# Two layers of recurrent, attention and state-space mixers with routed experts

A Trainium2 kernel in raw Bass, and a series of changes to it. Each change is traced through the code, then its result is given.

The kernel runs L = 2 layers over 256 tokens, with `xres` holding the residual stream and each engine executing its own program inside one `nc.Block()`. In each layer the sync engine streams projection and expert weights into `ring`, the pool engine loads `gain` and the small weights, and the tensor, scalar and vector engines compute norms, three kinds of mixer, the output product and a router. The experts run as `NG` = 8 group slots (`G`) and then `n_u` overflow units (`U`): each gathers tokens with a one-hot product, applies gate, up and down weights, and adds the result back to `xres`. Semaphores whose counts grow over the whole run order the engines, with thresholds computed from the layer, slot and unit indices. `gain` lies on `av` and `dec` lies on `conv`, so several waits also protect reused memory.

## The inputs

The reference program's inputs, by name, type and shape:

~~~text
x: float32 [1, 256, 1024]
norm1_g: float32 [2, 1024]
w_in: float32 [2, 1024, 2824]
m_bias_i: float32 [2, 4]
m_bias_f: float32 [2, 4]
m_conv_w: float32 [2, 4, 512]
m_conv_b: float32 [2, 512]
m_out_g: float32 [2, 4, 64]
a_q_g: float32 [2, 64]
a_k_g: float32 [2, 64]
a_out_g: float32 [2, 8, 64]
s_a_re: float32 [2, 16, 64]
s_a_im: float32 [2, 16, 64]
s_b_re: float32 [2, 16, 64, 16]
s_b_im: float32 [2, 16, 64, 16]
s_c_re: float32 [2, 16, 16, 64]
s_c_im: float32 [2, 16, 16, 64]
s_d: float32 [2, 16, 16]
s_log_dt: float32 [2, 16]
s_glu_w: float32 [2, 256, 256]
s_glu_b: float32 [2, 256]
s_out_g: float32 [2, 16, 16]
w_out: float32 [2, 1024, 1024]
norm2_g: float32 [2, 1024]
r_group_w: float32 [2, 1024, 4]
r_group_b: float32 [2, 4]
r_expert_w: float32 [2, 1024, 32]
r_expert_b: float32 [2, 32]
e_w_gate: float32 [2, 32, 1024, 512]
e_w_up: float32 [2, 32, 1024, 512]
e_w_down: float32 [2, 32, 512, 1024]
~~~

## The kernel

This version passes the check below. Parts that the changes do not touch are left out, as marked.

~~~python
from contextlib import ExitStack
import numpy as np
import concourse.bass as bass
from concourse import mybir
L = 2
T = 256
D = 1024
P = 128
NT = T // P
KD = D // P
DIN = 2824
MH, AH, HD = 4, 8, 64
SG, SH, SS = 16, 16, 64
ST = SG * SS // P
NE, DE = 32, 512
KF = DE // P
EG = 4
CAP = P // EG
NG = NE // EG
MAXU = 16
EPS = 1e-6
BIG = 1e6
NEG = -1e30
TURN = 6.283185
ROUND = 12582912.0
GRID = 3072.0
# ... lines 27 to 29 left out
ALU = mybir.AluOpType
ACT = mybir.ActivationFunctionType
X = mybir.AxisListType.X
C_IDENT = 0
C_MQK = 128
C_BEFORE = 256
C_ONES = 384
C_BLK = 512
C_CMASK = 640
C_T = 768
C_COS = C_T + T
C_SIN = C_COS + NT * 8
C_SEL = C_SIN + NT * 8
C_GID = C_SEL + MH * P
C_P = C_GID + NE
C_EPS = C_P + 1
C_MHALF = C_EPS + 1
NC = C_MHALF + 2
R_CW, R_CB, R_MG, R_AG, R_SG, R_SD, R_GB, R_LR, R_LI, R_DT = 0, 16, 20, 22, 26, 28, 30, 32, 40, 48
NR = 56
# ... lines 50 to 71 left out
def build(nc, out, consts, x, norm1_g, w_in, m_bias_i, m_bias_f, m_conv_w, m_conv_b, m_out_g, a_q_g, a_k_g, a_out_g,
          s_a_re, s_a_im, s_b_re, s_b_im, s_c_re, s_c_im, s_d, s_log_dt, s_glu_w, s_glu_b, s_out_g, w_out, norm2_g,
          r_group_w, r_group_b, r_expert_w, r_expert_b, e_w_gate, e_w_up, e_w_down):
    with ExitStack() as ctx:
        def sb(name, shape, dt=F32):
            return ctx.enter_context(nc.sbuf_tensor(name, shape, dt))
        def sem(name):
            return ctx.enter_context(nc.semaphore(name))
        ring = sb("ring", [P, 3, 8192])
        flat = ring[:, :, :].rearrange("p q n -> p (q n)")
        cst = sb("cst", [P, NC])
        xres = sb("xres", [P, NT, D])
        xs = sb("xs", [P, NT, D])
        hT = sb("hT", [P, KD, T])
# ... lines 86 to 98 left out
        scr = sb("scr", [P, 1024])
        conv = sb("conv", [P, 4, T + 3])
        qkm = sb("qkm", [P, 4, T])
        vm = sb("vm", [P, NT, T])
# ... lines 103 to 109 left out
        ctl = sb("ctl", [1, 2 + MAXU], I32)
        before = sb("before", [1, 2])
        idx = sb("idx", [P, 2, NT, 8], U32)
        gain = av[:, :, :].rearrange("p a n -> p (a n)")
        bmat = bc[:, 0, :, :].rearrange("p r (i h) -> p r i h", h=SH)
        cmat = bc[:, 1, :, :].rearrange("p r (c s) -> p r c s", s=SS)
        pm = xs[:, 1, 0:384]
        dec = conv[:, :, :].rearrange("p c n -> p (c n)")[:, 0:768].rearrange("p (b n) -> p b n", b=2)
        rnd = xs[:, 0, :].rearrange("p (i t) -> p i t", t=T)
        bu = xs[:, 0, :].rearrange("p (b c t) -> p b c t", b=2, c=2)
# ... lines 120 to 124 left out
        Y = qkT[:, 1, :, :].rearrange("p a t -> p (a t)")
# ... lines 126 to 134 left out
        PS = ctx.enter_context(nc.psum_tensor("PS", [P, 8, 512], F32))
        ident = cst[:, C_IDENT:C_IDENT + P]
        ones = cst[:, C_ONES:C_ONES + P]
        eps = cst[:, C_EPS:C_EPS + 1]
        s_cst = sem("constants_in")
        s_x = sem("x_in")
        s_gain = sem("gain_in")
        s_par = sem("small_weights_in")
        NPAR = 23
        s_win = [sem(f"w_in_{c}") for c in range(6)]
        s_wo = sem("w_out_in")
        s_q = [sem(f"quarter_in_{q}") for q in range(3)]
        s_ow = [sem(f"unit_weights_in_{c}") for c in range(3)]
        s_pj = sem("projected")
        s_sub = sem("sub_used")
        s_ou = [sem(f"unit_weights_used_{c}") for c in range(3)]
        s_ss = sem("square_sums")
        s_rs = sem("row_scales")
# ... lines 153 to 155 left out
        s_hTa = sem("hT_by_scalar")
        s_dr = sem("log_steps_spread")
        s_pcp = sem("columns_turned")
        s_pc = sem("columns_ready")
        s_cm = sem("C_masked")
        s_cTp = sem("C_turned")
        s_cT = sem("CT_ready")
        s_bb = sem("B_discrete")
# ... lines 164 to 172 left out
        s_cv = sem("conv_filled")
        s_cvz = sem("conv_zeros")
        s_cy = sem("conv_done")
        s_ce = sem("conv_exp")
# ... lines 177 to 182 left out
        s_gl = sem("gate_log")
        s_gm = sem("gate_rows")
        s_gTp = sem("gates_turned")
        s_gT = sem("gates_token_major")
# ... lines 187 to 206 left out
        s_pT = sem("a_probsT_ready")
        s_pv = sem("a_values")
        s_osq = sem("a_squares")
        s_ors = sem("a_scales")
# ... lines 211 to 228 left out
        s_mixs = sem("s_mixed")
        s_op = sem("out_product")
        s_x1 = sem("x_after_mixers")
        s_rp = sem("router_logits")
# ... lines 233 to 239 left out
        s_eup = sem("unit_experts_row")
        s_ctl = sem("units_ready")
        s_xf = sem("x_final")
        s_out = sem("stored")
        s_b0 = sem("before_zero")
        class Slots:
            def __init__(self, k, used):
                self.gate, self.up, self.down = used
                self.hit = sem(f"{k}_hits_ready")
                self.gath = sem(f"{k}_gathered")
                self.wt = sem(f"{k}_hits_turned")
                self.wpt = sem(f"{k}_hitsT_ready")
                self.xte = sem(f"{k}_xT_ready")
                self.eg = sem(f"{k}_gate_exp")
                self.h = sem(f"{k}_h_ready")
                self.hps = sem(f"{k}_h_turned")
                self.hte = sem(f"{k}_hT_ready")
                self.ys = sem(f"{k}_y_copied")
                self.comb = sem(f"{k}_combined")
        G = Slots("g", [(s_sub, 6, 2), (s_sub, 6, 4), (s_sub, 6, 6)])
        U = Slots("u", [(s, 1, 2) for s in s_ou])
        def wait_product(eng, product, n):
            s, per, c = product
            eng.wait_ge(s, n * per + c)
        def sc(o, n=ST):
            return small[:, o:o + n]
        ss, rs = sc(0, 2), sc(2, 2)
        mag, phih, phil, dtc, fr, fi, den, t0, t1 = (sc(8 + 8 * i) for i in range(9))
        emt = small[:, 80:88].rearrange("p (j h) -> p j h", j=NT)
        aT = small[:, 88:104].rearrange("p (j w h) -> p j w h", j=NT, w=2)
        mden = small[:, 104:112].rearrange("p (j h) -> p j h", j=NT)
        mss = small[:, 112:120].rearrange("p (j h) -> p j h", j=NT)
# ... lines 272 to 305 left out
        win_v = w_in.rearrange("l (p k) n -> l p k n", k=KD)
        wo_v = w_out.rearrange("l (k p) n -> l p k n", p=P)
        we_v = [w.rearrange("l e (p k) f -> (l e) p (k f)", p=P) for w in (e_w_gate, e_w_up, e_w_down)]
        CH = [[(2568, 256), (1024, 8)], [(0, 512)], [(512, 512)], [(1032, 512)], [(1544, 512)], [(2056, 512)]]
        def wchunk(c):
            w = sum(n for _, n in CH[c])
            return flat[:, 4096 * c:4096 * c + KD * w].rearrange("p (k n) -> p k n", k=KD)
        wout = ring[:, 0, :].rearrange("p (k n) -> p k n", k=KD)
        def at(ap, l):
            return ap[bass.ds(l, 1)]
        block = ctx.enter_context(nc.Block())
        def wait_apart(eng, s, value):
            value = eng.to_reg(value)
            eng.wait_ge(s_cst, 16)
            eng.wait_ge(s, value)
        def unit(u):
            if u < 2:
                return 0, P, range(u, AH, 2)
            h0 = (0, 4, 1, 5)[u - 2]
            return 1, T, range(h0, h0 + 3, 2)
        @block.sync
        def _(sp):
            def load_sub(kind, half, quarter, e0):
                src = we_v[kind][bass.ds(e0, EG), :, half * 2048:half * 2048 + 2048].rearrange("e p n -> p e n")
                sp.dma_start(ring[:, quarter, :].rearrange("p (e n) -> p e n", e=EG), src).then_inc(s_q[quarter], 16)
            sp.dma_start(xres[:, :, :], x_v).then_inc(s_x, 16)
            with sp.Fori(0, L) as l:
                for c in range(6):
                    a = 0
                    for i, (c0, n) in enumerate(CH[c]):
                        sp.dma_start(wchunk(c)[:, :, a:a + n],
                                     at(win_v, l)[0, :, :, c0:c0 + n]).then_inc(s_win[c], 16)
                        a += n
                wait_apart(sp, s_pj, 12 * l + 4)
                sp.dma_start(wout, at(wo_v, l)[0]).then_inc(s_wo, 16)
                wait_apart(sp, s_pj, 12 * l + 8)
                load_sub(0, 0, 1, l * NE)
                wait_apart(sp, s_pj, 12 * l + 12)
                load_sub(0, 1, 2, l * NE)
                wait_apart(sp, s_op, 2 * l + 2)
                load_sub(1, 0, 0, l * NE)
                with sp.Fori(0, NG - 1) as g:
                    for q in range(3, 9):
                        wait_apart(sp, s_sub, l * (6 * NG) + g * 6 + (q - 2))
                        load_sub(q % 6 // 2, q % 2, (q + 1) % 3, l * NE + g * EG + (EG if q >= 6 else 0))
                for q in range(3, 6):
                    wait_apart(sp, s_sub, l * (6 * NG) + (6 * (NG - 1) + q - 2))
                    load_sub(q // 2, q % 2, (q + 1) % 3, l * NE + (NG - 1) * EG)
                wait_apart(sp, s_ctl, l + 1)
                n_u = sp.value_load(ctl[0:1, 0:1], min_val=1, max_val=MAXU - 1)
                u_0 = sp.value_load(ctl[0:1, 1:2], min_val=0, max_val=L * (MAXU - 1))
                wait_apart(sp, s_sub, (l + 1) * (6 * NG))
                with sp.Fori(0, n_u) as u:
                    e = sp.value_load(ctl[0:1, bass.ds(u + 2, 1)], min_val=0, max_val=NE - 1)
                    for kind in range(3):
                        wait_apart(sp, s_ou[kind], u_0 + u + 1)
                        sp.dma_start(flat[:, 4096 * kind:4096 * kind + 4096],
                                     we_v[kind][bass.ds(l * NE + e, 1)][0]).then_inc(s_ow[kind], 16)
                wait_apart(sp, s_ou[2], u_0 + n_u + 1)
            sp.wait_ge(s_xf, L + 1)
            sp.dma_start(out_v, xres[:, :, :]).then_inc(s_out, 16)
            sp.wait_ge(s_out, 16)
        @block.gpsimd
        def _(pool):
            pool.dma_start(cst[:, :], consts).then_inc(s_cst, 16)
            def load_gain(g, l):
                pool.dma_start(gain, at(g, l)[0:1, :].broadcast_to([P, D])).then_inc(s_gain, 16)
            def rsqrt_rows(n):
                pool.wait_ge(s_ss, n + 1)
                pool.tensor_tensor(rs, ss, cst[:, C_MHALF:C_MHALF + 2], ALU.pow).then_inc(s_rs, 1)
            with pool.Fori(0, L) as l:
                wait_apart(pool, s_xf, l + 1)
                load_gain(norm1_g, l)
                n = 0
                def par(dst, src):
                    nonlocal n
                    n += 1
                    pool.dma_start(dst, src).then_inc(s_par, 16)
                def row(r, src, k):
                    par(rows[r:r + k, :], src)
                row(R_LR, at(s_a_re, l).rearrange("l (i a) s -> (l i) (a s)", a=2), ST)
                row(R_LI, at(s_a_im, l).rearrange("l (i a) s -> (l i) (a s)", a=2), ST)
                par(ldt[:, 0:2], at(s_log_dt, l).rearrange("l (i a) -> (l i) a", a=2))
# ... lines 389 to 406 left out
                par(rb[:, 4:36], at(r_expert_b, l).broadcast_to([P, NE]))
                assert n == NPAR, n
                pool.wait_ge(s_cst, 16)
                rsqrt_rows(2 * l)
                pool.wait_ge(s_phi, l + 1)
# ... lines 412 to 436 left out
                def turn_in(i):
                    b = i % 2
                    pool.wait_ge(s_bu, ST * l + (i + 1))
                    if i >= 2:
                        pool.wait_ge(s_xr, ST * l + (i - 1))
                    pool.tensor_tensor(ptmp[:, 0, :], tab[:, 0, i, :], bu[:, b, 1, :], ALU.mult)
                    pool.tensor_tensor(ptmp[:, 1, :], tab[:, 1, i, :], bu[:, b, 0, :], ALU.mult)
                    pool.drain()
                    pool.tensor_tensor(zz[:, b, 1, :], ptmp[:, 0, :], ptmp[:, 1, :], ALU.subtract).then_inc(s_wi, 1)
                    pool.drain()
                def turn_out(i):
                    b = i % 2
                    pool.wait_ge(s_zi, ST * l + (i + 1))
                    pool.tensor_tensor(ptmp[:, 0, :], tab[:, 1, i, :], zz[:, b, 0, :], ALU.mult)
                    pool.tensor_tensor(ptmp[:, 1, :], tab[:, 0, i, :], zz[:, b, 1, :], ALU.mult)
                    pool.drain()
                    pool.tensor_tensor(bu[:, b, 1, :], ptmp[:, 0, :], ptmp[:, 1, :], ALU.add).then_inc(s_xi, 1)
                    pool.drain()
                pool.wait_ge(s_tab, 2 * l + 1)
                turn_in(0)
                for i in range(ST):
                    if i + 1 == ST // 2:
                        pool.wait_ge(s_tab, 2 * l + 2)
                    if i + 1 < ST:
                        turn_in(i + 1)
                    turn_out(i)
                wait_apart(pool, s_pv, 6 * l + 6)
                load_gain(norm2_g, l)
                rsqrt_rows(2 * l + 1)
        @block.scalar
        def _(act):
            def slots(S, n):
                act.wait_ge(S.gath, n + 1)
                act.copy(xTe, PS[:, 0:2, :].rearrange("p b n -> p (b n)")).then_inc(S.xte, 1)
                wait_product(act, S.gate, n)
                act.activation(es, PS[:, 2, :], ACT.Exp, scale=-1.0).then_inc(S.eg, 1)
                act.wait_ge(S.hps, n + 1)
                act.copy(hTe, PS[:, 4, :]).then_inc(S.hte, 1)
                wait_product(act, S.down, n)
                act.copy(Y, PS[:, 6:8, :].rearrange("p b n -> p (b n)")).then_inc(S.ys, 1)
            def half_turned(n, j):
                for b in (1, 3):
                    act.wait_ge(s_xT, 8 * n + 4 * j + b + 1)
                    act.copy(hT[:, 2 * b:2 * b + 2, :].rearrange("p k t -> p (k t)"), PS[:, b, :]).then_inc(s_hTa, 1)
            act.wait_ge(s_cst, 16)
            with act.Fori(0, L) as l:
                half_turned(l, 0)
                act.wait_ge(s_pc, l + 1)
                act.activation(dtc, pc[:, R_DT:R_DT + ST], ACT.Exp).then_inc(s_dt, 1)
                act.wait_ge(s_lr, l + 1)
                act.activation(mag, t0, ACT.Exp).then_inc(s_mag, 1)
                act.wait_ge(s_pj, 12 * l + 1)
                act.copy(uT[:, :, :].rearrange("p a n -> p (a n)"), PS[:, 0, :]).then_inc(s_uT, 1)
                act.wait_ge(s_cvz, l + 1)
                for c in range(2):
                    act.wait_ge(s_pj, 12 * l + (3 + c))
                    act.copy(conv[:, 2 * c:2 * c + 2, 3:T + 3],
                             PS[:, 2 + c, :].rearrange("p (a t) -> p a t", a=2)).then_inc(s_cv, 1)
                act.wait_ge(s_cTp, l + 1)
                act.copy(cT[:, :, :].rearrange("p a n -> p (a n)"), PS[:, 5, :]).then_inc(s_cT, 1)
                act.wait_ge(s_gf, l + 1)
                act.activation(gr[:, 2, :], gr[:, 1, :], ACT.Exp)
                act.drain()
                act.activation(gr[:, 2, :], gr[:, 2, :], ACT.Ln, bias=1.0).then_inc(s_gl, 1)
                for j in range(NT):
                    act.wait_ge(s_pj, 12 * l + (5 + j))
                    act.copy(vm[:, j, :], PS[:, j, 0:256]).then_inc(s_vm, 1)
                    act.activation(so[:, j, :], PS[:, j, 256:512], ACT.Exp, scale=-1.0).then_inc(s_oe, 1)
# ... lines 505 to 507 left out
                for a in range(2):
                    for j in range(NT):
                        act.wait_ge(s_pj, 12 * l + (7 + 2 * a + j))
                        act.copy(qk[:, j, a, :], PS[:, 2 * (1 - a) + j, :]).then_inc(s_aq, 1)
                act.wait_ge(s_gT, l + 1)
# ... lines 513 to 520 left out
                for j in range(NT):
                    act.wait_ge(s_pj, 12 * l + (11 + j))
                    act.copy(av[:, j, :], PS[:, 2 + j, :]).then_inc(s_av, 1)
                def rms(out_, in_, w):
                    act.activation(out_, in_, ACT.Ln, bias=eps, scale=1.0 / w)
                    act.drain()
                    return act.activation(out_, out_, ACT.Exp, scale=-0.5)
# ... lines 528 to 538 left out
                def copy_bu(i):
                    act.wait_ge(s_bup, ST * l + (i + 1))
                    if i >= 2:
                        act.wait_ge(s_y, ST * l + (i - 1))
                    act.copy(bu[:, i % 2, :, :].rearrange("p c t -> p (c t)"), PS[:, 6, :]).then_inc(s_bu, 1)
# ... lines 544 to 569 left out
                act.wait_ge(s_ym, l + 1)
                act.activation(scr[:, 512:1024], PS[:, 7, :], ACT.Ln, bias=eps)
                act.drain()
                act.activation(scr[:, 512:1024], scr[:, 512:1024], ACT.Exp, scale=-0.5).then_inc(s_yr, 1)
                half_turned(l, 1)
                act.wait_ge(s_rg, l + 1)
                act.activation(pex, pex, ACT.Exp).then_inc(s_rge, 1)
                act.wait_ge(s_rv, l + 1)
                act.activation(dif, dif, ACT.Exp).then_inc(s_rve, 1)
                with act.Fori(0, NG) as g:
                    slots(G, l * NG + g)
                wait_apart(act, s_ctl, l + 1)
                n_u = act.value_load(ctl[0:1, 0:1], min_val=1, max_val=MAXU - 1)
                u_0 = act.value_load(ctl[0:1, 1:2], min_val=0, max_val=L * (MAXU - 1))
                with act.Fori(0, n_u) as u:
                    slots(U, u_0 + u)
        @block.vector
        def _(dve):
            V = nc.vector
            V.memset(conv[:, :, 0:3], 0.0).then_inc(s_cvz, 1)
            V.memset(before[:, :], 0.0).then_inc(s_xf, 1)
            V.drain()
            def norm_rows(n, l, gi):
                for j in range(NT):
                    V.tensor_tensor_reduce(xs[:, j, :], xres[:, j, :], xres[:, j, :], 1.0, 0.0, ALU.mult, ALU.add,
                                           ss[:, j:j + 1])
                V.drain()
                V.tensor_scalar(ss, ss, 1.0 / D, EPS, ALU.mult, ALU.add).then_inc(s_ss, 1)
                dve.wait_ge(s_rs, 2 * l + (gi + 1))
                dve.wait_ge(s_gain, 32 * l + (16 * gi + 16))
                for j in range(NT):
                    last = V.scalar_tensor_tensor(xs[:, j, :], xres[:, j, :], rs[:, j:j + 1], gain, ALU.mult, ALU.mult)
                last.then_inc(s_xs, 1)
                for b in (0, 2):
                    dve.wait_ge(s_xT, 8 * l + (4 * gi + b + 1))
                    V.tensor_copy(hT[:, 2 * b:2 * b + 2, :].rearrange("p k t -> p (k t)"), PS[:, b, :]).then_inc(s_hTv, 1)
            def slots(S, n, s):
                iota = cst[:, C_T:C_T + P]
                for j in range(NT):
                    V.tensor_scalar(hit[:, 0, j, :], iota, s[:, j, 0:1], None, ALU.is_equal)
                    V.tensor_scalar(hitw[:, j, :], iota, s[:, j, 0:1], wgt[:, j, 0:1], ALU.is_equal, ALU.mult)
                    V.tensor_scalar(hit2[:, j, :], iota, s[:, j, 1:2], wgt[:, j, 1:2], ALU.is_equal, ALU.mult)
                V.drain()
                for j in range(NT):
                    V.tensor_tensor(hitw[:, j, :], hitw[:, j, :], hit2[:, j, :], ALU.add)
                    last = V.scalar_tensor_tensor(hit[:, 0, j, :], iota, s[:, j, 1:2], hit[:, 0, j, :], ALU.is_equal,
                                                  ALU.add)
                last.then_inc(S.hit, 1)
                V.drain()
                V.tensor_scalar(s, s, -float(P), None, ALU.add)
                dve.wait_ge(S.wt, n + 1)
                V.tensor_copy(hitT.rearrange("p j t -> p (j t)"), PS[:, 5, 0:256]).then_inc(S.wpt, 1)
                dve.wait_ge(S.eg, n + 1)
                V.tensor_scalar(es, es, 1.0, None, ALU.add)
                V.drain()
                V.reciprocal(es, es)
                V.drain()
                V.tensor_tensor(es, es, PS[:, 2, :], ALU.mult)
                V.drain()
                wait_product(dve, S.up, n)
                V.tensor_tensor(hx, es, PS[:, 3, :], ALU.mult).then_inc(S.h, 1)
                dve.wait_ge(S.comb, n + 1)
                for j in range(NT):
                    V.tensor_tensor(xres[:, j, :], xres[:, j, :], PS[:, 2 * j:2 * j + 2, :].rearrange("p b n -> p (b n)"),
                                    ALU.add)
                V.drain()
            def bcast(ap, n):
                return ap.unsqueeze(len(ap.shape)).broadcast_to(list(ap.shape) + [n])
            dve.wait_ge(s_cst, 16)
            dve.wait_ge(s_x, 16)
            with dve.Fori(0, L) as l:
                dve.wait_ge(s_par, l * (16 * NPAR) + 16 * NPAR)
                V.tensor_copy(ldt[:, 2:2 + P].rearrange("i (a s) -> i a s", a=2),
                              ldt[:, 0:2].unsqueeze(2).broadcast_to([ST, 2, SS])).then_inc(s_dr, 1)
                norm_rows(2 * l, l, 0)
                dve.wait_ge(s_pcp, l + 1)
                V.tensor_copy(pc[:, :], PS[:, 4, 0:NR]).then_inc(s_pc, 1)
                V.drain()
                cm = scr[:, 0:512].rearrange("p (r c a s) -> p r c a s", r=2, c=2, a=2)
# ... lines 649 to 669 left out
                V.tensor_tensor(phil, t1, phih, ALU.subtract).then_inc(s_phi, 1)
                dve.wait_ge(s_pj, 12 * l + 2)
                gf, gn, gl, gB, ga, gM = (gr[:, i, :] for i in range(6))
                V.tensor_scalar(gf, PS[0:MH, 1, 256:512], bi[:, 1:2], None, ALU.add)
                V.tensor_scalar(ga, PS[0:MH, 1, 0:256], bi[:, 0:1], None, ALU.add)
                V.drain()
                V.scalar_tensor_tensor(gn, gf, -1.0, gf, ALU.mult, ALU.min).then_inc(s_gf, 1)
                for c in range(4):
                    if c % 2 == 0:
                        dve.wait_ge(s_cv, 2 * l + (c // 2 + 1))
                    V.tensor_scalar(qkm[:, c, :], conv[:, c, 0:T], pc[:, R_CW + c:R_CW + c + 1],
                                    pc[:, R_CB + c:R_CB + c + 1], ALU.mult, ALU.add)
                for k in range(1, 4):
                    V.drain()
                    if k == 3:
                        dve.wait_ge(s_cTp, l + 1)
                    for c in range(4):
                        last = V.scalar_tensor_tensor(qkm[:, c, :], conv[:, c, k:k + T],
                                                      pc[:, R_CW + 4 * k + c:R_CW + 4 * k + c + 1], qkm[:, c, :],
                                                      ALU.mult, ALU.add)
                last.then_inc(s_cy, 1)
                dve.wait_ge(s_gl, l + 1)
                V.scalar_tensor_tensor(gf, gf, 0.0, gl, ALU.min, ALU.subtract)
                V.drain()
                V.tensor_tensor_scan(gB, cst[0:MH, C_ONES:C_ONES + 1].broadcast_to([MH, T]), gf, 0.0, ALU.mult, ALU.add)
                V.drain()
                V.tensor_tensor(ga, ga, gB, ALU.subtract)
# ... lines 697 to 699 left out
                V.scalar_tensor_tensor(gB, gB, -1.0, gM, ALU.mult, ALU.subtract)
                V.tensor_scalar(gM, gM, -1.0, None, ALU.mult).then_inc(s_gm, 1)
                dve.wait_ge(s_ce, l + 1)
                qf = qkm[:, :, :].rearrange("p c t -> p (c t)")
# ... lines 704 to 721 left out
                last.then_inc(s_qn, 1)
                dve.wait_ge(s_gTp, l + 1)
                V.tensor_copy(aT.rearrange("p j w h -> p (j w h)"), PS[:, 4, 0:16]).then_inc(s_gT, 1)
                for h in range(MH):
                    dve.wait_ge(s_de, MH * l + (h + 1))
                    dve.wait_ge(s_sp, MH * l + (h + 1))
                    if h >= 1:
                        dve.wait_ge(s_np, MH * l + h)
                    V.scalar_tensor_tensor(pm, PS[:, 5, 0:384], 0.125, dec[:, h % 2, :], ALU.mult,
                                           ALU.mult).then_inc(s_pm, 1)
                dve.wait_ge(s_np, MH * l + MH)
                V.memset(conv[:, :, 0:3], 0.0).then_inc(s_cvz, 1)
                dve.wait_ge(s_fl, l + 1)
                V.tensor_copy(mden, PS[:, 5, 384:392].rearrange("p (j h) -> p j h", j=NT))
                V.drain()
                V.scalar_tensor_tensor(mden, mden, -1.0, mden, ALU.mult, ALU.max)
                V.drain()
                V.tensor_tensor(mden, mden, emt, ALU.max)
                V.drain()
                V.reciprocal(mden, mden)
                V.drain()
                hm = qkm[:, 0:2, :].rearrange("p c (h d) -> p c h d", h=MH)
                V.tensor_tensor(hm, PS[:, 7, :].rearrange("p (j h d) -> p j h d", j=NT, h=MH), bcast(mden, HD), ALU.mult)
# ... lines 745 to 778 left out
                def mix_m():
                    dve.wait_ge(s_hmT, l + 1)
                    for c in range(2):
                        last = V.tensor_scalar(mixT[:, c, :], PS[:, 7, T * c:T * c + T], pc[:, R_MG + c:R_MG + c + 1],
                                               None, ALU.mult)
                    last.then_inc(s_mixm, 1)
                va, vb = scr[:, 0:256], scr[:, 256:512]
                def turn_in(i):
                    b = i % 2
                    dve.wait_ge(s_bu, ST * l + (i + 1))
                    if i >= 2:
                        dve.wait_ge(s_xi, ST * l + (i - 1))
                    V.tensor_tensor(va, tab[:, 0, i, :], bu[:, b, 0, :], ALU.mult)
                    V.tensor_tensor(vb, tab[:, 1, i, :], bu[:, b, 1, :], ALU.mult)
                    V.drain()
                    V.tensor_tensor(zz[:, b, 0, :], va, vb, ALU.add)
                    V.drain()
                    V.tensor_tensor_scan(zz[:, b, 0, :], mag[:, i:i + 1].broadcast_to([P, T]), zz[:, b, 0, :], 0.0,
                                         ALU.mult, ALU.add)
                def turn_out(i):
                    b = i % 2
                    dve.wait_ge(s_wi, ST * l + (i + 1))
                    V.tensor_tensor_scan(zz[:, b, 1, :], mag[:, i:i + 1].broadcast_to([P, T]), zz[:, b, 1, :], 0.0,
                                         ALU.mult, ALU.add).then_inc(s_zi, 1)
                    V.drain()
                    V.tensor_tensor(va, tab[:, 0, i, :], zz[:, b, 0, :], ALU.mult)
                    V.tensor_tensor(vb, tab[:, 1, i, :], zz[:, b, 1, :], ALU.mult)
                    V.drain()
                    V.tensor_tensor(bu[:, b, 0, :], va, vb, ALU.subtract).then_inc(s_xr, 1)
                    V.drain()
                def maxima(u):
                    j, w, hs = unit(u)
                    m = amx[:, j, hs.start:hs.stop:2]
                    dve.wait_ge(s_as, 6 * l + (u + 1))
                    V.tensor_reduce(m, PS[:, u % 2, :].rearrange("p (h k) -> p h k", k=w), X, ALU.max)
                    V.drain()
                    V.tensor_scalar(m, m, -0.125, None, ALU.mult).then_inc(s_mx, 1)
                def turned(u):
                    dve.wait_ge(s_pTp, 6 * l + (u + 1))
                    if u >= 2:
                        dve.wait_ge(s_pv, 6 * l + (u - 1))
                    V.tensor_copy(probT[:, u % 2, :], PS[:, 2 + u % 2, :]).then_inc(s_pT, 1)
                def heads(j):
                    dve.wait_ge(s_pv, 6 * l + (2 if j == 0 else 6))
                    dve.wait_ge(s_pr, 6 * l + (2 if j == 0 else 6))
                    V.reciprocal(ars[:, j, :], ars[:, j, :])
# ... lines 825 to 938 left out
                for j in range(NT):
                    dve.wait_ge(s_op, 2 * l + (j + 1))
                    V.tensor_tensor(xres[:, j, :], xres[:, j, :],
                                    PS[:, 2 * j:2 * j + 2, :].rearrange("p b n -> p (b n)"), ALU.add)
                V.drain()
# ... lines 944 to 1022 left out
                V.tensor_scalar(su, su, -(float(CAP) + BIG), None, ALU.add)
                V.tensor_scalar(one1, uend[0:1, NE - 1:NE], 1.0, None, ALU.max)
                V.drain()
                V.tensor_copy(ctl[:, 0:1], one1)
                V.tensor_copy(ctl[:, 1:2], before[:, 0:1])
                V.drain()
                V.tensor_tensor(before[:, 0:1], before[:, 0:1], one1, ALU.add)
                dve.wait_ge(s_eup, l + 1)
                V.tensor_copy(ctl[:, 2:2 + MAXU], PS[0:1, 1, 128:128 + MAXU]).then_inc(s_ctl, 1)
                with dve.Fori(0, NG) as g:
                    slots(G, l * NG + g, sg)
                wait_apart(dve, s_ctl, l + 1)
                n_u = dve.value_load(ctl[0:1, 0:1], min_val=1, max_val=MAXU - 1)
                u_0 = dve.value_load(ctl[0:1, 1:2], min_val=0, max_val=L * (MAXU - 1))
                with dve.Fori(0, n_u) as u:
                    slots(U, u_0 + u, su)
                V.tensor_copy(before[:, 1:2], one1).then_inc(s_xf, 1)
        @block.tensor
        def _(pe):
            def turn_xs(l, gi):
                pe.wait_ge(s_xs, 2 * l + (gi + 1))
                for k in range(KD):
                    for j in range(NT):
                        o = (k % 2) * T + j * P
                        last = pe.transpose(PS[:, k // 2, o:o + P], xs[:, j, k::KD], ident)
                    if k % 2:
                        last.then_inc(s_xT, 1)
                pe.wait_ge(s_hTv, 4 * l + (2 * gi + 2))
                pe.wait_ge(s_hTa, 4 * l + (2 * gi + 2))
            def slots(S, n, strips):
                pe.wait_ge(S.hit, n + 1)
                for k in range(KD):
                    for j in range(NT):
                        last = pe.matmul(PS[:, k // 4, P * (k % 4):P * (k % 4) + P], xs[:, j, k::KD], hit[:, 0, j, :],
                                         start=j == 0, stop=j == NT - 1)
                last.then_inc(S.gath, 1)
                for j in range(NT):
                    last = pe.transpose(PS[:, 5, P * j:P * j + P], hitw[:, j, :], ident)
                last.then_inc(S.wt, 1)
                pe.wait_ge(S.xte, n + 1)
                m = P // strips
                for kind, bank in ((0, 2), (1, 3)):
                    for k in range(KD):
                        arrived(n, kind, k, KD)
                        for j in range(strips):
                            last = pe.matmul(PS[m * j:m * j + m, bank, :], xTe[:, P * k + m * j:P * k + m * j + m],
                                             weight(kind, j, k, 0), start=k == 0, stop=k == KD - 1)
                        used(last, kind, k, KD)
                pe.wait_ge(S.h, n + 1)
                for c in range(KF):
                    last = pe.transpose(PS[:, 4, P * c:P * c + P], hx[:, c::KF], ident)
                last.then_inc(S.hps, 1)
                pe.wait_ge(S.hte, n + 1)
                for c in range(KF):
                    arrived(n, 2, c, KF)
                    for n2 in range(2):
                        for j in range(strips):
                            last = pe.matmul(PS[m * j:m * j + m, 6 + n2, :], hTe[:, P * c + m * j:P * c + m * j + m],
                                             weight(2, j, c, n2), start=c == 0, stop=c == KF - 1)
                    used(last, 2, c, KF)
                pe.wait_ge(S.ys, n + 1)
                pe.wait_ge(S.wpt, n + 1)
                for j in range(NT):
                    for n2 in range(2):
                        last = pe.matmul(PS[:, 2 * j + n2, :], hitT[:, j, :], Y[:, 512 * n2:512 * n2 + 512],
                                         start=True, stop=True)
                last.then_inc(S.comb, 1)
            def quarter(kind, k, n):
                q = 2 * kind + 2 * k // n
                return (q + 1) % 3, q // 3
            def group_arrived(n, kind, k, nk):
                if k % (nk // 2) == 0:
                    r, i = quarter(kind, k, nk)
                    pe.wait_ge(s_q[r], n * 32 + (16 * i + 16))
            def group_weight(kind, j, k, n2):
                nk = KD if kind < 2 else KF
                w = D * DE // P // nk
                o = 2048 * j + w * (k % (nk // 2)) + 512 * n2
                return ring[:, quarter(kind, k, nk)[0], o:o + 512]
            def group_used(last, kind, k, nk):
                if k % (nk // 2) == nk // 2 - 1:
                    last.then_inc(s_sub, 1)
            def unit_arrived(n, kind, k, nk):
                if k == 0:
                    pe.wait_ge(s_ow[kind], n * 16 + 16)
            def unit_weight(kind, j, k, n2):
                o = 4096 * kind + (512 * k if kind < 2 else 1024 * k + 512 * n2)
                return flat[:, o:o + 512]
            def unit_used(last, kind, k, nk):
                if k == nk - 1:
                    last.then_inc(s_ou[kind], 1)
            for s in s_ou:
                pe.sem_inc(s, 1)
            pe.wait_ge(s_cst, 16)
            with pe.Fori(0, L) as l:
                wait_apart(pe, s_par, l * (16 * NPAR) + 16 * NPAR)
                pe.transpose(PS[:, 4, 0:R_DT], rows[:, :], ident[0:R_DT, 0:R_DT])
                wait_apart(pe, s_dr, l + 1)
                pe.transpose(PS[:, 4, R_DT:NR], ldt[:, 2:2 + P], ident[0:ST, 0:ST]).then_inc(s_pcp, 1)
                turn_xs(l, 0)
                def by_feature(job, bank, half, c, col, m, o=0):
                    for k in range(KD):
                        last = pe.matmul(PS[o:o + m, bank, T * half:T * half + T], wchunk(c)[:, k, col:col + m],
                                         hT[:, k, :], start=k == 0, stop=k == KD - 1)
                    if job:
                        last.then_inc(s_pj, 1)
                def by_token(j, bank, c):
                    for k in range(KD):
                        last = pe.matmul(PS[:, bank, :], hT[:, k, P * j:P * j + P], wchunk(c)[:, k, 0:512],
                                         start=k == 0, stop=k == KD - 1)
                    last.then_inc(s_pj, 1)
                pe.wait_ge(s_win[0], 32 * l + 32)
                by_feature(0, 0, 0, 0, 0, P)
# ... lines 1136 to 1142 left out
                for i in range(4):
                    last = pe.transpose(PS[:, 5, P * i:P * i + P], scr[:, P * i:P * i + P], ident)
                last.then_inc(s_cTp, 1)
                pe.wait_ge(s_win[2], 16 * l + 16)
                pe.wait_ge(s_uT, l + 1)
                by_token(0, 0, 2)
                pe.wait_ge(s_gf, l + 1)
                by_token(1, 1, 2)
                pe.wait_ge(s_win[3], 16 * l + 16)
                for j in range(NT):
                    pe.wait_ge(s_cv, 2 * l + (j + 1))
                    by_token(j, 2 + j, 3)
                wait_apart(pe, s_gm, l + 1)
                for j in range(NT):
                    for w, r in enumerate((4, 3)):
                        o = 8 * j + 4 * w
                        last = pe.transpose(PS[:, 4, o:o + MH], gr[:, r, P * j:P * j + P], ident[0:MH, 0:MH])
                last.then_inc(s_gTp, 1)
                pe.wait_ge(s_win[4], 16 * l + 16)
                for j in range(NT):
                    pe.wait_ge(s_oe, 2 * l + (j + 1))
                    by_token(j, j, 4)
                mqk = cst[:, C_MQK:C_MQK + P]
                def decay(h):
# ... lines 1167 to 1175 left out
                def score(h):
                    r = slice(64 * (h % 2), 64 * (h % 2) + 64)
                    for o, s0, t0_, n in ((0, 0, 0, T), (T, P, P, P)):
                        last = pe.matmul(PS[:, 5, o:o + n], qkm[r, 2 + h // 2, s0:s0 + P], qkm[r, h // 2, t0_:t0_ + n],
                                         start=True, stop=True)
                    last.then_inc(s_sp, 1)
# ... lines 1182 to 1259 left out
                def values(u):
                    j, w, hs = unit(u)
                    pe.wait_ge(s_pT, 6 * l + (u + 1))
                    for i, h in enumerate(hs):
                        for k in range(w // P):
                            last = pe.matmul(PS[:, 4 + j, HD * h:HD * h + HD], probT[:, u % 2, w * i + P * k:w * i + P * k + P],
                                             av[:, k, HD * h:HD * h + HD], start=k == 0, stop=k == w // P - 1)
                    last.then_inc(s_pv, 1)
                bu_product(0)
                bu_product(1)
# ... lines 1270 to 1323 left out
                for j in range(NT):
                    for n2 in range(2):
                        for k in range(KD):
                            last = pe.matmul(PS[:, 2 * j + n2, :], mixT[:, k, P * j:P * j + P],
                                             wout[:, k, 512 * n2:512 * n2 + 512], start=k == 0, stop=k == KD - 1)
                    last.then_inc(s_op, 1)
                turn_xs(l, 1)
                for j in range(NT):
# ... lines 1332 to 1334 left out
                last.then_inc(s_rp, 1)
                pe.wait_ge(s_mk, l + 1)
                bef = cst[:, C_BEFORE:C_BEFORE + P]
                pe.matmul(PS[:, 1, 0:NE], bef, mks[:, 0, :], start=True, stop=True)
                pe.matmul(PS[:, 1, NE:2 * NE], ones, mks[:, 0, :], start=True, stop=False)
                pe.matmul(PS[:, 1, NE:2 * NE], bef, mks[:, 1, :], start=False, stop=True)
                pe.matmul(PS[:, 1, 2 * NE:3 * NE], ones, mks[:, 0, :], start=True, stop=False)
                pe.matmul(PS[:, 1, 2 * NE:3 * NE], ones, mks[:, 1, :], start=False, stop=True).then_inc(s_rk, 1)
                pe.wait_ge(s_eu, l + 1)
                pe.matmul(PS[0:1, 1, P:P + MAXU], euc, ident[:, 0:MAXU], start=True, stop=True).then_inc(s_eup, 1)
                arrived, weight, used = group_arrived, group_weight, group_used
                wait_apart(pe, s_ctl, l + 1)
                with pe.Fori(0, NG) as g:
                    slots(G, l * NG + g, EG)
                arrived, weight, used = unit_arrived, unit_weight, unit_used
                n_u = pe.value_load(ctl[0:1, 0:1], min_val=1, max_val=MAXU - 1)
                u_0 = pe.value_load(ctl[0:1, 1:2], min_val=0, max_val=L * (MAXU - 1))
                with pe.Fori(0, n_u) as u:
                    slots(U, u_0 + u, 1)
_INS = ["x", "norm1_g", "w_in", "m_bias_i", "m_bias_f", "m_conv_w", "m_conv_b", "m_out_g", "a_q_g", "a_k_g", "a_out_g",
        "s_a_re", "s_a_im", "s_b_re", "s_b_im", "s_c_re", "s_c_im", "s_d", "s_log_dt", "s_glu_w", "s_glu_b", "s_out_g",
        "w_out", "norm2_g", "r_group_w", "r_group_b", "r_expert_w", "r_expert_b", "e_w_gate", "e_w_up", "e_w_down"]
def kernel(**inputs):
# ... lines 1358 to 1365 left out
    args = [nc.dram_tensor(name, a.shape, _mybir.dt.from_np(a.dtype), kind="ExternalInput").ap()
            for name, a in arrays.items()]
    out = nc.dram_tensor("out_0_dram", (1, T, D), _mybir.dt.float32, kind="ExternalOutput").ap()
# ... lines 1369 to 1372 left out
~~~

## The check

Each version is built for the chip and then run in the instruction-level simulator with its race detector on. The run must end, and the outputs must be finite and agree with the reference within bounds. A version can fail by a data race (a PSUM bank conflict among them), a semaphore race, a deadlock, NaN or inf, wrong values, a read of memory that it has not written, or a refusal by the build. The simulator fills memory that was never written with NaN and refuses most reads of bytes that still belong to an earlier tile.

## Change 1, to the kernel above

~~~diff
--- before.py
+++ after.py
@@ -256,8 +256,9 @@
                 self.hte = sem(f"{k}_hT_ready")
                 self.ys = sem(f"{k}_y_copied")
                 self.comb = sem(f"{k}_combined")
+                self.xadd = sem(f"{k}_x_added")
         G = Slots("g", [(s_sub, 6, 2), (s_sub, 6, 4), (s_sub, 6, 6)])
-        U = Slots("u", [(s, 1, 2) for s in s_ou])
+        U = Slots("u", [(s, 1, 1) for s in s_ou])
         def wait_product(eng, product, n):
             s, per, c = product
             eng.wait_ge(s, n * per + c)
@@ -358,11 +359,11 @@
                 with sp.Fori(0, n_u) as u:
                     e = sp.value_load(ctl[0:1, bass.ds(u + 2, 1)], min_val=0, max_val=NE - 1)
                     for kind in range(3):
-                        wait_apart(sp, s_ou[kind], u_0 + u + 1)
+                        wait_apart(sp, s_ou[kind], u_0 + u)
                         sp.dma_start(flat[:, 4096 * kind:4096 * kind + 4096],
                                      we_v[kind][bass.ds(l * NE + e, 1)][0]).then_inc(s_ow[kind], 16)
-                wait_apart(sp, s_ou[2], u_0 + n_u + 1)
-            sp.wait_ge(s_xf, L + 1)
+                wait_apart(sp, s_ou[2], u_0 + n_u)
+            sp.wait_ge(s_xf, L)
             sp.dma_start(out_v, xres[:, :, :]).then_inc(s_out, 16)
             sp.wait_ge(s_out, 16)
         @block.gpsimd
@@ -374,7 +375,7 @@
                 pool.wait_ge(s_ss, n + 1)
                 pool.tensor_tensor(rs, ss, cst[:, C_MHALF:C_MHALF + 2], ALU.pow).then_inc(s_rs, 1)
             with pool.Fori(0, L) as l:
-                wait_apart(pool, s_xf, l + 1)
+                wait_apart(pool, s_xf, l)
                 load_gain(norm1_g, l)
                 n = 0
                 def par(dst, src):
@@ -587,7 +588,7 @@
         def _(dve):
             V = nc.vector
             V.memset(conv[:, :, 0:3], 0.0).then_inc(s_cvz, 1)
-            V.memset(before[:, :], 0.0).then_inc(s_xf, 1)
+            V.memset(before[:, :], 0.0)
             V.drain()
             def norm_rows(n, l, gi):
                 for j in range(NT):
@@ -605,6 +606,8 @@
                     V.tensor_copy(hT[:, 2 * b:2 * b + 2, :].rearrange("p k t -> p (k t)"), PS[:, b, :]).then_inc(s_hTv, 1)
             def slots(S, n, s):
                 iota = cst[:, C_T:C_T + P]
+                dve.wait_ge(S.gath, n)
+                dve.wait_ge(S.wt, n)
                 for j in range(NT):
                     V.tensor_scalar(hit[:, 0, j, :], iota, s[:, j, 0:1], None, ALU.is_equal)
                     V.tensor_scalar(hitw[:, j, :], iota, s[:, j, 0:1], wgt[:, j, 0:1], ALU.is_equal, ALU.mult)
@@ -630,8 +633,9 @@
                 V.tensor_tensor(hx, es, PS[:, 3, :], ALU.mult).then_inc(S.h, 1)
                 dve.wait_ge(S.comb, n + 1)
                 for j in range(NT):
-                    V.tensor_tensor(xres[:, j, :], xres[:, j, :], PS[:, 2 * j:2 * j + 2, :].rearrange("p b n -> p (b n)"),
-                                    ALU.add)
+                    last = V.tensor_tensor(xres[:, j, :], xres[:, j, :],
+                                           PS[:, 2 * j:2 * j + 2, :].rearrange("p b n -> p (b n)"), ALU.add)
+                last.then_inc(S.xadd, 1)
                 V.drain()
             def bcast(ap, n):
                 return ap.unsqueeze(len(ap.shape)).broadcast_to(list(ap.shape) + [n])
@@ -1111,8 +1115,6 @@
             def unit_used(last, kind, k, nk):
                 if k == nk - 1:
                     last.then_inc(s_ou[kind], 1)
-            for s in s_ou:
-                pe.sem_inc(s, 1)
             pe.wait_ge(s_cst, 16)
             with pe.Fori(0, L) as l:
                 wait_apart(pe, s_par, l * (16 * NPAR) + 16 * NPAR)
~~~

The change drops the start-up increments of `s_xf` and `s_ou`, lowers the waits on them by one, adds `S.gath` and `S.wt` waits on the vector engine, and increments a new `S.xadd`. Two things are to be checked: whether every lowered threshold matches the increments that remain, and whether the vector engine's reads of `PS` into `xres` finish before the next slot's gather overwrites those banks.

Without the memset's increment, `s_xf` gains 1 per layer, from `V.tensor_copy(before[:, 1:2], one1).then_inc(s_xf, 1)`. That gives `l` on entry to layer `l` and `L` after the loop, the two values now waited for. Each `s_ou[kind]` gains 1 per unit from `unit_used`: `u_0 + u` before unit `u_0 + u`, and `n + 1` after product `n`, which is what `(s, 1, 1)` yields as `n * 1 + 1`. The waits on `S.gath` and `S.wt` at `n` ask for what slot `n - 1` delivered, because its vector code already waited for `S.wt` at `n`, and the tensor engine turns the hits after the gather. Every threshold has its increments.

The additions into `xres` read banks 0 to 3 of `PS`; the next gather writes banks 0 and 1. After the additions the vector program has `V.drain()`, which by the Trainium skill's PSUM page waits for the engine to go idle, and only then the instructions that raise `S.hit`. The gather waits for `S.hit` at `n + 1`. The reads have therefore ended, also where `U` follows `G`.

Verdict: it passes the check.

Result: the version passed the check.

## Change 2, to the kernel above

~~~diff
--- before.py
+++ after.py
@@ -374,7 +374,7 @@
                 pool.wait_ge(s_ss, n + 1)
                 pool.tensor_tensor(rs, ss, cst[:, C_MHALF:C_MHALF + 2], ALU.pow).then_inc(s_rs, 1)
             with pool.Fori(0, L) as l:
-                wait_apart(pool, s_xf, l + 1)
+                wait_apart(pool, s_xf, l)
                 load_gain(norm1_g, l)
                 n = 0
                 def par(dst, src):
@@ -587,7 +587,7 @@
         def _(dve):
             V = nc.vector
             V.memset(conv[:, :, 0:3], 0.0).then_inc(s_cvz, 1)
-            V.memset(before[:, :], 0.0).then_inc(s_xf, 1)
+            V.memset(before[:, :], 0.0)
             V.drain()
             def norm_rows(n, l, gi):
                 for j in range(NT):
~~~

The change removes the `s_xf` increment from the memset of `before` and lowers the pool engine's wait on `s_xf` at the head of each layer to `l`. Two things are to be checked: whether the load of `gain` at `s_xf` equal to `l` follows the previous layer's last use of that memory, and whether the sync engine's wait for `L + 1` matches the increments that remain.

At layer 0 the pool engine waits for `s_xf` at 0 and loads `gain` before any vector read, since `norm_rows` waits for `s_gain`. At layer 1 it waits for 1, which comes from layer 0's last vector instruction, `V.tensor_copy(before[:, 1:2], one1).then_inc(s_xf, 1)`. The second norm's reads of `gain` raise `s_xs`. The tensor engine waits for that in `turn_xs(l, 1)`, ahead of every slot, and the vector engine's slots wait for `S.comb` from those slots. The increment therefore follows the last use of `gain`, and this place holds.

The sync engine ends with `sp.wait_ge(s_xf, L + 1)`, which is 3 for `L = 2`. The memset of `before` used to supply 1 and each layer's closing copy supplies 1. With the memset's increment gone the count is 0 + 2 = 2. Once layer 1's copy has run, the vector loop is over and the count stands at 2 for good. The sync engine stays at that wait, the store of `xres` to `out_v` is never issued, and the block cannot end.

Verdict: it deadlocks.

Result: the version deadlocked.

~~~text
DeadlockException: Deadlock detected!
simulate(): machine quiescent with 5 timeline(s) still parked — deadlock:
  The program has branches, so an instruction said to be still to come may never run.
  Core 0: SP is stuck at I-299 (DMACopy, kernel.py:366): x_final (Sem213) is 2 and must be >= 3. Everything found on this core that adds to it has run; DVE I-1603 (TensorCopy, kernel.py:1039) is the last in program order.
  Core 0: DVE is stuck at I-2459 (EventSemaphore): barrier_Pool_Activation_PE_DVE_SP_release (Sem97) is 0 and must be >= 1. PL I-2464 (EventSemaphore) would add 4, but comes 1 instruction after I-2463, where PL is stuck.
[cut]
~~~

## Change 3, on top of change 1

~~~diff
--- before.py
+++ after.py
@@ -315,10 +315,8 @@
         def at(ap, l):
             return ap[bass.ds(l, 1)]
         block = ctx.enter_context(nc.Block())
-        def wait_apart(eng, s, value):
-            value = eng.to_reg(value)
+        def alone(eng):
             eng.wait_ge(s_cst, 16)
-            eng.wait_ge(s, value)
         def unit(u):
             if u < 2:
                 return 0, P, range(u, AH, 2)
@@ -337,32 +335,35 @@
                         sp.dma_start(wchunk(c)[:, :, a:a + n],
                                      at(win_v, l)[0, :, :, c0:c0 + n]).then_inc(s_win[c], 16)
                         a += n
-                wait_apart(sp, s_pj, 12 * l + 4)
+                sp.wait_ge(s_pj, 12 * l + 4)
                 sp.dma_start(wout, at(wo_v, l)[0]).then_inc(s_wo, 16)
-                wait_apart(sp, s_pj, 12 * l + 8)
+                sp.wait_ge(s_pj, 12 * l + 8)
                 load_sub(0, 0, 1, l * NE)
-                wait_apart(sp, s_pj, 12 * l + 12)
+                sp.wait_ge(s_pj, 12 * l + 12)
                 load_sub(0, 1, 2, l * NE)
-                wait_apart(sp, s_op, 2 * l + 2)
+                sp.wait_ge(s_op, 2 * l + 2)
                 load_sub(1, 0, 0, l * NE)
                 with sp.Fori(0, NG - 1) as g:
                     for q in range(3, 9):
-                        wait_apart(sp, s_sub, l * (6 * NG) + g * 6 + (q - 2))
+                        sp.wait_ge(s_sub, l * (6 * NG) + g * 6 + (q - 2))
                         load_sub(q % 6 // 2, q % 2, (q + 1) % 3, l * NE + g * EG + (EG if q >= 6 else 0))
                 for q in range(3, 6):
-                    wait_apart(sp, s_sub, l * (6 * NG) + (6 * (NG - 1) + q - 2))
+                    sp.wait_ge(s_sub, l * (6 * NG) + (6 * (NG - 1) + q - 2))
                     load_sub(q // 2, q % 2, (q + 1) % 3, l * NE + (NG - 1) * EG)
-                wait_apart(sp, s_ctl, l + 1)
+                sp.wait_ge(s_ctl, l + 1)
+                alone(sp)
                 n_u = sp.value_load(ctl[0:1, 0:1], min_val=1, max_val=MAXU - 1)
                 u_0 = sp.value_load(ctl[0:1, 1:2], min_val=0, max_val=L * (MAXU - 1))
-                wait_apart(sp, s_sub, (l + 1) * (6 * NG))
+                sp.wait_ge(s_sub, (l + 1) * (6 * NG))
+                alone(sp)
                 with sp.Fori(0, n_u) as u:
                     e = sp.value_load(ctl[0:1, bass.ds(u + 2, 1)], min_val=0, max_val=NE - 1)
                     for kind in range(3):
-                        wait_apart(sp, s_ou[kind], u_0 + u)
+                        sp.wait_ge(s_ou[kind], u_0 + u)
                         sp.dma_start(flat[:, 4096 * kind:4096 * kind + 4096],
                                      we_v[kind][bass.ds(l * NE + e, 1)][0]).then_inc(s_ow[kind], 16)
-                wait_apart(sp, s_ou[2], u_0 + n_u)
+                sp.wait_ge(s_ou[2], u_0 + n_u)
+                alone(sp)
             sp.wait_ge(s_xf, L)
             sp.dma_start(out_v, xres[:, :, :]).then_inc(s_out, 16)
             sp.wait_ge(s_out, 16)
@@ -375,7 +376,8 @@
                 pool.wait_ge(s_ss, n + 1)
                 pool.tensor_tensor(rs, ss, cst[:, C_MHALF:C_MHALF + 2], ALU.pow).then_inc(s_rs, 1)
             with pool.Fori(0, L) as l:
-                wait_apart(pool, s_xf, l)
+                pool.wait_ge(s_xf, l)
+                alone(pool)
                 load_gain(norm1_g, l)
                 n = 0
                 def par(dst, src):
@@ -461,7 +463,8 @@
                     if i + 1 < ST:
                         turn_in(i + 1)
                     turn_out(i)
-                wait_apart(pool, s_pv, 6 * l + 6)
+                pool.wait_ge(s_pv, 6 * l + 6)
+                alone(pool)
                 load_gain(norm2_g, l)
                 rsqrt_rows(2 * l + 1)
         @block.scalar
@@ -579,7 +582,8 @@
                 act.activation(dif, dif, ACT.Exp).then_inc(s_rve, 1)
                 with act.Fori(0, NG) as g:
                     slots(G, l * NG + g)
-                wait_apart(act, s_ctl, l + 1)
+                act.wait_ge(s_ctl, l + 1)
+                alone(act)
                 n_u = act.value_load(ctl[0:1, 0:1], min_val=1, max_val=MAXU - 1)
                 u_0 = act.value_load(ctl[0:1, 1:2], min_val=0, max_val=L * (MAXU - 1))
                 with act.Fori(0, n_u) as u:
@@ -1035,7 +1039,8 @@
                 V.tensor_copy(ctl[:, 2:2 + MAXU], PS[0:1, 1, 128:128 + MAXU]).then_inc(s_ctl, 1)
                 with dve.Fori(0, NG) as g:
                     slots(G, l * NG + g, sg)
-                wait_apart(dve, s_ctl, l + 1)
+                dve.wait_ge(s_ctl, l + 1)
+                alone(dve)
                 n_u = dve.value_load(ctl[0:1, 0:1], min_val=1, max_val=MAXU - 1)
                 u_0 = dve.value_load(ctl[0:1, 1:2], min_val=0, max_val=L * (MAXU - 1))
                 with dve.Fori(0, n_u) as u:
@@ -1055,6 +1060,7 @@
                 pe.wait_ge(s_hTa, 4 * l + (2 * gi + 2))
             def slots(S, n, strips):
                 pe.wait_ge(S.hit, n + 1)
+                pe.wait_ge(S.xadd, n)
                 for k in range(KD):
                     for j in range(NT):
                         last = pe.matmul(PS[:, k // 4, P * (k % 4):P * (k % 4) + P], xs[:, j, k::KD], hit[:, 0, j, :],
@@ -1117,9 +1123,11 @@
                     last.then_inc(s_ou[kind], 1)
             pe.wait_ge(s_cst, 16)
             with pe.Fori(0, L) as l:
-                wait_apart(pe, s_par, l * (16 * NPAR) + 16 * NPAR)
+                pe.wait_ge(s_par, l * (16 * NPAR) + 16 * NPAR)
+                alone(pe)
                 pe.transpose(PS[:, 4, 0:R_DT], rows[:, :], ident[0:R_DT, 0:R_DT])
-                wait_apart(pe, s_dr, l + 1)
+                pe.wait_ge(s_dr, l + 1)
+                alone(pe)
                 pe.transpose(PS[:, 4, R_DT:NR], ldt[:, 2:2 + P], ident[0:ST, 0:ST]).then_inc(s_pcp, 1)
                 turn_xs(l, 0)
                 def by_feature(job, bank, half, c, col, m, o=0):
@@ -1154,7 +1162,9 @@
                 for j in range(NT):
                     pe.wait_ge(s_cv, 2 * l + (j + 1))
                     by_token(j, 2 + j, 3)
-                wait_apart(pe, s_gm, l + 1)
+                pe.wait_ge(s_gm, l + 1)
+                pe.wait_ge(s_pc, l + 1)
+                alone(pe)
                 for j in range(NT):
                     for w, r in enumerate((4, 3)):
                         o = 8 * j + 4 * w
@@ -1345,7 +1355,8 @@
                 pe.wait_ge(s_eu, l + 1)
                 pe.matmul(PS[0:1, 1, P:P + MAXU], euc, ident[:, 0:MAXU], start=True, stop=True).then_inc(s_eup, 1)
                 arrived, weight, used = group_arrived, group_weight, group_used
-                wait_apart(pe, s_ctl, l + 1)
+                pe.wait_ge(s_ctl, l + 1)
+                alone(pe)
                 with pe.Fori(0, NG) as g:
                     slots(G, l * NG + g, EG)
                 arrived, weight, used = unit_arrived, unit_weight, unit_used
~~~

The change replaces `wait_apart` by direct waits, some followed by `alone`, and adds tensor-engine waits on `S.xadd` in `slots` and on `s_pc` before the gate transposes. Two things are to be checked: whether each direct wait keeps the semaphore and count its guarded access needs, and whether `S.xadd` and `s_pc` reach their thresholds without depending on work behind the new waits.

`wait_apart` waited for `s_cst` at 16 and then for the named semaphore. Each replacement names the same semaphore and expression: `12 * l + 4`, `12 * l + 8` and `12 * l + 12` on `s_pj`, `2 * l + 2` on `s_op`, `u_0 + u` on `s_ou[kind]`, `l` on `s_xf`. On the pool, scalar, vector and tensor engines `alone` still follows with `s_cst` at 16. Where it is dropped, the sync engine issues weight loads, which read nothing of `cst`. Every guarded access keeps its count.

The vector engine raises `S.xadd` in slot `n - 1` after `S.comb` at `n`, given by the tensor engine's slot `n - 1`. `S.hit` at `n + 1`, waited for just before, is raised after those additions and a `V.drain()`, so `S.xadd` already stands at `n`.

`s_pc` rises once a layer, on the copy of `PS[:, 4, 0:NR]`. That copy needs `s_pcp` and, through `norm_rows`, `s_xT`; the tensor engine raises both at the layer's head, ahead of this wait. `s_gm` comes later in the same vector program.

Verdict: it passes the check.

Result: the version passed the check.

## Change 4, to the kernel above

~~~diff
--- before.py
+++ after.py
@@ -1152,7 +1152,8 @@
                 for j in range(NT):
                     pe.wait_ge(s_cv, 2 * l + (j + 1))
                     by_token(j, 2 + j, 3)
-                wait_apart(pe, s_gm, l + 1)
+                pe.wait_ge(s_gm, l + 1)
+                wait_apart(pe, s_pc, l + 1)
                 for j in range(NT):
                     for w, r in enumerate((4, 3)):
                         o = 8 * j + 4 * w
~~~

The change makes the tensor engine's wait on `s_gm` before the gate transposes a direct one and follows it with a `wait_apart` on `s_pc` at `l + 1`. Two things are to be checked: whether `gr` is complete when the transposes read it, and whether `s_pc` reaches `l + 1` in each layer without depending on tensor-engine work behind this wait.

The transposes read `gr[:, r, ...]` for `r` 4 and 3, which the vector engine names `ga` and `gB`. The last printed write of `gB` is followed by `V.tensor_scalar(gM, gM, -1.0, None, ALU.mult).then_inc(s_gm, 1)`, later also than the subtraction into `ga`; the Trainium skill's PSUM page calls the vector queue strict FIFO. The direct wait keeps the semaphore and the count `l + 1`; what it loses is a wait for `s_cst`, which the tensor engine passed before its loop and which `wait_apart` on the next line repeats. `gr` is as complete when it is read as in the kernel above, which passes.

`s_pc` gains 1 per layer on `V.tensor_copy(pc[:, :], PS[:, 4, 0:NR]).then_inc(s_pc, 1)`. That copy waits for `s_pcp`, raised by the transpose of `ldt` at the head of the tensor engine's layer. The `norm_rows` before it waits for `s_xT`, raised in `turn_xs(l, 0)`. Both precede the new wait on the tensor engine. In the vector program the copy also precedes the `s_gm` instruction, so `s_pc` stands at `l + 1` from earlier work, and the transposes overwrite bank 4 after its columns were copied.

Verdict: it passes the check.

Result: the version passed the check.
